# A change to a kernel

A Trainium2 kernel in raw Bass. Each change is traced through the code before it is run; then its result is given, and at the end why.

## The inputs

From the reference program:

~~~python
D_MODEL = 1024
BATCH = 1
SEQ = 256
DEPTH = 2
HEAD_DIM = 64
EPS = 1e-6
SWA_Q_HEADS = 8
SWA_KV_HEADS = 2
SWA_GROUP = SWA_Q_HEADS // SWA_KV_HEADS
WINDOW = 128
BLOCK = 128
SWA_WIDTH = SWA_Q_HEADS * HEAD_DIM
KV_WIDTH = SWA_KV_HEADS * HEAD_DIM
SSM_WIDTH = D_MODEL // 2
SSM_GROUP_CH = 16
SSM_GROUPS = SSM_WIDTH // SSM_GROUP_CH
SSM_STATE = 64
DT_MIN = 0.001
DT_MAX = 0.1
EVEN_IN = SWA_WIDTH + 2 * KV_WIDTH + SSM_WIDTH
EVEN_MIX = SWA_WIDTH + SSM_WIDTH
SB_HEADS = D_MODEL // HEAD_DIM
SB_WIDTH = SB_HEADS * HEAD_DIM
SB_BLOCK = 128
D_FF = -(-8 * D_MODEL // (3 * 256)) * 256
N_EVEN = (DEPTH + 1) // 2
N_ODD = DEPTH // 2
DEPTH_2 = 1
GLA_HEADS = 4
GLA_DK = 64
GLA_DV = 128
GLA_LOWRANK = 16
GLA_TAU = 16.0
GLA_CHUNK = 64
MOBA_HEADS = 8
MOBA_DH = 64
MOBA_BLOCK = 256
MOBA_TOPK = 3
MOBA_QCHUNK = 128
REL_BUCKETS = 32
REL_MAX_DIST = 128
MEM_LEN = 256
MEM_HEADS = 4
MEM_DH = 128
N_GROUPS = 4
EXPERTS_PER_GROUP = 8
N_EXPERTS = N_GROUPS * EXPERTS_PER_GROUP
def setup_inputs(seed=0):
    out = dict(first_inputs(seed))
    for name, value in second_inputs(seed + 1).items():
        if name != "x":
            out[name + "_2"] = value
    return out
def setup_inputs(seed=0):
    import zlib
    import numpy as np
    out = dict(_drawn_inputs(seed))
    spreads = {}
    factors = {'even_norm': 3.682,
     'q_norm': 5.761,
     'k_norm': 8.0,
     'sinks': 4.31,
     'ssm_a_re': 56.502,
     'ssm_c_im': 2.692,
     'ssm_b_glu': 8.0,
     'odd_norm': 2.729,
     'g_mem_2': 8.0,
     'g_mix_2': 3.109,
     'b_alpha_2': 3.601,
     'g_gla_head_2': 3.69,
     'g_cross_2': 8.0,
     'b_router_group_2': 28.896,
     'b_router_expert_2': 57.288,
     'g_final_2': 8.057,
     'g_moe_2': 8.0,
     'w_router_group_2': 2.77,
     'w_router_expert_2': 2.835}
    for name, (base, spread) in spreads.items():
        noise = np.random.default_rng([zlib.crc32(name.encode()), seed]).standard_normal(out[name].shape)
        drawn = base * np.exp(spread * noise) if base else spread * noise
        out[name] = __import__('jax').numpy.asarray(drawn.astype(out[name].dtype))
    for name, factor in factors.items():
        out[name] = (out[name] * factor).astype(out[name].dtype)
    return out
~~~

## The kernel

This version passes the check below. Parts that the changes do not touch are left out, as marked.

~~~python
from contextlib import ExitStack
import math
import numpy as np
import concourse.bass as bass
from concourse import mybir
F32 = mybir.dt.float32
F32R = mybir.dt.float32r
I32 = mybir.dt.int32
U32 = mybir.dt.uint32
ALU = mybir.AluOpType
ACT = mybir.ActivationFunctionType
AX = mybir.AxisListType
P = 128
T = 256
# ... lines 15 to 21 left out
CHUNK = 4
CHUNKS = T // CHUNK
D_FF = 2816
REL_BUCKETS, REL_MAX_DIST = 32, 128
GLA_HEADS, GLA_CHUNK, GLA_TAU = 4, 64, 16.0
MOBA_HEADS = 8
MEM_HEADS = 4
N_GROUPS, PER_GROUP, N_EXPERTS, D_EXPERT = 4, 8, 32, 512
OFF_QG, OFF_KG, OFF_VG, OFF_RG, OFF_ALR = 0, 256, 512, 1024, 1536
OFF_QM, OFF_KM, OFF_VM, OFF_ZG, OFF_ZM = 1552, 2064, 2576, 3088, 4112
SLABS = 12
RING = 6
HI_SLABS = 4
PIECE = 2048
UNIT = 256
FFN_UNITS = D_FF // UNIT
LOOP_UNITS = 4
LOOP_PIECES = 3 * LOOP_UNITS
SLOTS = 32
TEAM = P // SLOTS
TEAMS = N_EXPERTS // TEAM
TEAM_PIECES = TEAM * 6
EXTRA = 10
EXPERT_SLAB = (7, 2, 3, 6, 4, 5, 10, 11, 8, 0, 9, 1)
STREAM = [("u", 2), ("kv", 1), ("q", 2), ("glu", 1), ("even_out_b", 2), ("even_out_a", 2), ("ffn0", 3 * FFN_UNITS),
          ("odd_q0", 2), ("odd_k0", 2), ("odd_v0", 2), ("odd_q1", 2), ("odd_k1", 2), ("odd_v1", 2),
          ("odd_out", 4), ("ffn1", 3 * FFN_UNITS),
          ("g_q", 1), ("g_k", 1), ("g_v", 2), ("g_r", 2), ("m_q", 2), ("m_k", 2), ("m_v", 2),
          ("z", 8), ("proj_g", 2), ("proj_m", 2), ("mix_out", 4),
          ("mem_k", 2), ("c_q", 2), ("mem_v", 2), ("c_out", 2), ("moe", TEAMS * TEAM_PIECES)]
FIRST_PIECE = {}
_n = 0
for _name, _count in STREAM:
    FIRST_PIECE[_name] = _n
    _n += _count
SPLIT_NAMES = (["ffn0"] + [f"odd_{c}{half}" for half in range(2) for c in "qkv"]
               + ["odd_out", "ffn1", "g_q", "g_k", "g_v", "g_r", "m_q", "m_k", "m_v", "z", "proj_g", "proj_m", "mix_out",
                  "mem_k", "c_q", "mem_v", "c_out"])
SPLIT_TILES = ["swa_o", "sb0_o", "sb1_o", "moba_o", "g_oT", "c_o"]
SPLIT_PIECES = [FIRST_PIECE[name] + i for name in SPLIT_NAMES for i in range(dict(STREAM)[name])]
SPLIT_NO = {k: h for h, k in enumerate(SPLIT_PIECES)}
SPLIT_NORMS = (1, 2, 3, 4, 5, 6)
PAIR_BANKS = {("odd_q0", 0): 6, ("odd_q0", 1): 7, ("g_q", 0): 6, ("g_k", 0): 7, ("c_q", 0): 6, ("c_q", 1): 7}
OUT_HI_SLABS = {SLABS - HI_SLABS + SPLIT_NO[FIRST_PIECE["c_out"] + i] % HI_SLABS: i for i in range(2)}
EXPERT_FREE = [None if slab == 7 else FIRST_PIECE["c_q"] + 2 if slab == 6 else
               FIRST_PIECE["c_out"] + OUT_HI_SLABS[slab] + 1 if slab in OUT_HI_SLABS else
               FIRST_PIECE["mem_v"] + 2 if slab >= 8 else
               max(k for k in range(FIRST_PIECE["moe"]) if k % RING == slab) + 1 for slab in EXPERT_SLAB]
VA = ["v", "a"]
ATTENTION = [("_s", ["v"] * 8), ("_pt", VA * 4), ("_o", ["v", "a"])]
def attention_tiles(name):
    return [(name + part, who) for part, who in ATTENTION]
TILE_PLAN = ([("cols", ["v"]), ("norm0", VA * 2), ("u", ["a"] * 2), ("ssm_c", ["v"] * 2), ("kv", ["a"]),
              ("ssm_w", ["a"] * 8), ("q", ["a"]), ("ssm_k", ["a"]), ("q", ["a"]), ("swa_qT", ["a"] * 2), ("swa_kT", ["a"]),
              ("swa_s", ["v"] * 8)]
             + [("glu", ["a"] * 2), ("swa_pt", VA * 4), ("swa_o", ["v"] * 2), ("norm1", ["v"] * 4), ("norm2", ["v"] * 4), ("odd_q0", ["v"] * 2), ("odd_k0", ["v"] * 2), ("sb0_s", ["v"] * 8), ("odd_v0", VA),
                ("odd_q1", ["v"] * 2), ("odd_k1", ["v"] * 2), ("sb0_pt", VA * 4), ("sb0_o", ["v"] * 2), ("sb1_s", ["v"] * 8), ("odd_v1", VA),
# ... lines 79 to 87 stand in the diff
                ("router", ["v"] * 2), ("rank", ["v"])])
TILE_NO, TILE_WHO, TILE_COUNT = {}, [], {}
for _name, _who in TILE_PLAN:
    for _w in _who:
        _i = TILE_COUNT.get(_name, 0)
        TILE_NO[(_name, _i)] = len(TILE_WHO)
        TILE_COUNT[_name] = _i + 1
        TILE_WHO.append(_w)
ROW_NORM = {0: 0, 1: 8, 2: 16, 3: 24, 4: 32, 6: 40, 7: 48, 5: 56}
ROW_LOADS, MISC_LOADS = 18, 9
RESIDUAL_NO = {"even_out": 0, "ffn0": 1, "odd_out": 2, "ffn1": 3, "mix_out": 4, "c_out": 5, "moe": 6}
ROW_D, ROW_BGLU, ROW_BALPHA, ROW_QN, ROW_KN, ROW_ARE, ROW_AIM, ROW_FINAL, ROWS = 64, 68, 72, 74, 75, 76, 92, 108, 116
ROW_MOE, COLS = ROWS, ROWS + KT
ROUTE_FILLERS = 22, 6
GLU_FILLERS = 56
FILLERS = {}
RAW_NORMS = (1, 2, 3, 4)
RESIDUALS_BEFORE = {1: 1, 2: 2, 3: 3, 4: 4, 6: 5, 7: 6, 8: 7}
def bucket_ranges():
    n = np.arange(T)
    exact = REL_BUCKETS // 2
    nf = np.maximum(n, 1).astype(np.float32)
    large = exact + (np.log(nf / exact) / math.log(REL_MAX_DIST / exact) * (REL_BUCKETS - exact)).astype(np.int32)
    b = np.where(n < exact, n, np.minimum(large, REL_BUCKETS - 1))
    return [(int(k), int(n[b == k].min()), int(n[b == k].max())) for k in np.unique(b)]
class Order:
    def __init__(self, engine, sem):
        self.engine, self.sem, self.count = engine, sem, 0
    def mark(self, instruction):
        self.count += 1
        instruction.then_inc(self.sem, 1)
        return self.count
    def done(self, instruction):
        self.engine.wait_ge(self.sem, self.mark(instruction))
def build(nc, a, out):
    with ExitStack() as ctx:
        def sb(name, shape, dt=F32):
            return ctx.enter_context(nc.sbuf_tensor(name, shape, dt))
        def sb_over(name, shape, first, floats):
            return nc.alloc_sbuf_tensor_at(name, shape, F32R, offset=first + 4 * floats)
        def next_byte():
            return -(-nc.sbuf_base // 32) * 32
        def sem(name):
            return ctx.enter_context(nc.semaphore(name))
        ring_byte = next_byte()
        ring = sb("ring", [P, SLABS, PIECE])
        X = sb("X", [P, 2, D])
        XN = sb("XN", [P, 2, D])
        HT_byte = next_byte()
        HT = sb("HT", [P, KT, T])
        MT_byte = next_byte()
        MT = sb("MT", [P, KT, T])
        ident = sb("ident", [P, P])
        cols = sb("cols", [P, COLS])
        fixed = sb("fixed", [P, 2304])
        mask_swa, mask_sb, scan_heads = (fixed[:, 384 * i:384 * (i + 1)] for i in range(3))
        scan_chunks = fixed[:, 1152:1152 + T]
# ... lines 145 to 206 left out
        m_q, m_k, m_v = at(3072, 4, T), at(4096, 4, T), at(5120, 2, 512)
        g_la, g_b, g_d1, g_d2 = at(6144, 2, T), at(6656, 2, T), at(7168, 2, T), at(7680, 2, T)
        g_x = [at(8192 + 512 * i, 2, T) for i in range(4)]
        g_kl, g_att, g_st, g_o = at(10240, 2, T), at(10752, 2, 4, P), at(11776, 2, 3, P), at(12544, 2, 4, P)
        g_gain = at(13568, 512)
        alrT = at(14080, T)
        S2, PT2 = at(6144, 8, 384), at(9216, 8, 384)
        g_osq = at(14336, 2, 4, P)
        sig = [at(c, 2, T) for c in (15360, 15872, 0, 512, 1024, 1536, 2048, 2560)]
# ... lines 216 to 237 left out
        earlier, ones, slot_no = at(4736, P), at(4864, P), at(4992, TEAM, SLOTS)
# ... lines 239 to 245 left out
        BT = XN[:, :, :].rearrange("p a (h k) -> p (a h) k", k=T)
        ps = ctx.enter_context(nc.psum_tensor("ps", [P, 8, 512], F32))
# ... lines 248 to 257 left out
        bias_stored, bias_loaded = sem("bias_stored"), sem("bias_loaded")
# ... lines 259 to 287 left out
        scored, expd, probs = sem("scores_ready"), sem("exp_ready"), sem("probs_ready")
        gla_y, gla_l, gla_d, gla_e, gla_in = (sem("gla_gate_arg"), sem("gla_log"), sem("gla_decay_args"),
# ... lines 290 to 332 left out
        def wait_all_emptied(eng, name):
            n = TILE_COUNT[name]
            for i in range(max(0, n - 2), n):
                wait_emptied(eng, name, i)
        def over_teams(eng, first, team, lower=None, peel=False):
# ... lines 338 to 356 left out
        ATT = {"moba": 0, "c": 1}
        block = ctx.enter_context(nc.Block())
        @block.sync
        def _(sp):
# ... lines 361 to 494 left out
            for name, off, n in (("g_q", OFF_QG, 1), ("g_k", OFF_KG, 1), ("g_v", OFF_VG, 2), ("g_r", OFF_RG, 2),
                                 ("m_q", OFF_QM, 2), ("m_k", OFF_KM, 2), ("m_v", OFF_VM, 2), ("z", OFF_ZG, 8)):
# ... lines 497 to 510 left out
        def _(pool):
# ... lines 512 to 573 left out
            pool.dma_start(BT, bass.AP(bias_dram.tensor, offset=P - 1, ap=[[383, P], [P * 384, 8], [1, T]]))\
                .then_inc(bias_loaded, 16)
# ... lines 576 to 587 left out
        def _(act):
# ... lines 589 to 621 left out
            def softmax_exp(name, S, heads, spans, scale=1.0):
                act.wait_ge(scored, ATT[name] + 1)
                for k, (c0, c1) in enumerate(spans):
                    for h in range(heads):
                        i = k * heads + h
                        ins = act.activation(S[:, h, c0:c1], S[:, h, c0:c1], ACT.Exp, bias=sm[:, 16 + i:17 + i],
                                             scale=scale, accum_out=sm[:, 32 + i:33 + i])
                return ins
# ... lines 630 to 822 left out
                    act.activation(four(S1, part), four(S1, part), ACT.Exp).then_inc(sb_expd, 1)
                if half == 0:
                    piece_hi_part("odd_v1", 1)
                pt_odd(name, A1, 384)
                for i in range(2):
                    out_hi_part(name + "_o", i, 4 * half + 2 * i)
                if half == 0:
                    for n in (0, 1):
                        piece_hi_part("odd_out", n)
            for n in range(3):
                piece_hi_part("ffn1", n)
            norm_columns_split(3)
            norm_sq(3, X)
            piece_hi_part("ffn1", 3)
            glu(1)
            piece_hi_part("g_q", 0)
            piece_hi_part("g_k", 0)
            piece_hi_part("g_v", 0)
            norm_columns_split(4)
            norm_sq(4, X)
            act.wait_ge(normed, 10)
            def empty_scaled(name, i, dst):
                b = full_tile(act, name, i)
                for tb in range(2):
                    ins = act.activation(dst[:, tb, 256 * i:256 * i + 256], b[:, tb * 256:tb * 256 + 256], ACT.Copy,
                                         scale=ms[:, 26 + tb:27 + tb])
                ins.then_inc(emptied["a"], 1)
            piece_hi_part("g_v", 1)
            piece_hi_part("g_r", 0)
            piece_hi_part("g_r", 1)
            for name, dst, later in (("g_v", g_v, "m_q"), ("g_r", g_r, "m_k")):
                for i in range(2):
                    empty_scaled(name, i, dst)
                    piece_hi_part(later, i)
            wait_emptied(act, "g_r", 1)
            act.activation(at(14336, 2, 512), g_r, ACT.Sigmoid).then_inc(r_sig, 1)
            for later in ("m_v", "z"):
                for i in range(2):
                    piece_hi_part(later, i)
            for i in range(2):
                empty_scaled("m_v", i, m_v)
                piece_hi_part("z", 2 + i)
            act.wait_ge(gla_y, 1)
            o.done(act.activation(g_d1, g_la, ACT.Abs))
            o.done(act.activation(g_d1, g_d1, ACT.Exp, scale=-1.0))
            act.activation(g_d2, g_d1, ACT.Ln, bias=one[:, 0:1]).then_inc(gla_l, 1)
            act.wait_ge(gla_d, 1)
            act.activation(g_x[0], g_d1, ACT.Exp, scale=1.0 / GLA_TAU)
            act.activation(g_x[1], g_d1, ACT.Exp, scale=-1.0 / GLA_TAU)
            act.activation(g_x[2], g_d2, ACT.Exp, scale=1.0 / GLA_TAU)
            act.activation(ssm[:, 21, 0:8], g_b.rearrange("p a (n c) -> p (a n) c", c=GLA_CHUNK)[:, :, GLA_CHUNK - 1],
                           ACT.Exp, scale=1.0 / GLA_TAU)
            act.activation(g_x[3], g_b, ACT.Exp, scale=1.0 / GLA_TAU).then_inc(gla_e, 1)
            def gates(tiles):
                for i in tiles:
                    wait_emptied(act, "z", i)
# ... lines 879 to 892 stand in the diff
                out_hi_part("moba_o", i, 4 + 2 * i)
# ... lines 894 to 900 stand in the diff
            norm_sq(5, mem_raw)
            def merged_hi(i):
                act.wait_ge(summed, i + 1)
                act.activation(HT_hi[:, 2 * i:2 * i + 2, :], HT[:, 2 * i:2 * i + 2, :], ACT.Copy).then_inc(summed_hi, 1)
            piece_hi_part("mix_out", 0)
            piece_hi_part("mix_out", 1)
            merged_hi(0)
            merged_hi(1)
            piece_hi_part("mix_out", 2)
            merged_hi(2)
            merged_hi(3)
            piece_hi_part("mix_out", 3)
            piece_hi_part("mem_k", 0)
            norm_columns_split(5, HTm_hi)
            piece_hi_part("mem_k", 1)
            piece_hi_part("c_q", 0)
            norm_sq(6, X)
            piece_hi_part("c_q", 1)
            empty("mem_k", 1, c_k[:, 2:4, :], 2)
            norm_columns_split(6)
            for i in range(2):
                piece_hi_part("mem_v", i)
            empty("c_q", 1, c_q[:, 2:4, :], 2)
            piece_hi_part("c_out", 0)
            softmax_exp("c", S3, 4, ((0, T), (T, 2 * T)), scale=float(P) ** -0.5).then_inc(expd, 1)
            empty("mem_v", 1, c_v[:, :, 256:512], 2)
            pt_odd("c", PT3, 512, 4)
            piece_hi_part("c_out", 1)
            for i in range(2):
                out_hi_part("c_o", i, 2 * i)
            norm_sq(7, X)
            norm_columns(7)
            act.wait_ge(rt_root, 1)
            for tb in range(2):
                act.activation(XN[:, tb, :].rearrange("p (k c) -> p c k", k=KT),
                               X[:, tb, :].rearrange("p (c k) -> p c k", k=KT), ACT.Copy,
                               scale=ms[:, 32 + tb:33 + tb]).then_inc(normed, 1)
            act.wait_ge(rt_arg, 1)
            for tb in range(2):
                q = rt[:, 128 * tb:128 * tb + 128]
                act.activation(q[:, 88:92], q[:, 32:36], ACT.Exp, bias=q[:, 93:94], accum_out=q[:, 92:93])
                act.activation(q[:, 94:95], q[:, 120:121], ACT.Exp).then_inc(rt_exp, 1)
            def gathered(g):
                act.wait_ge(m_gathered, g * 2 + 1)
                for kt in range(4):
                    act.activation(mGT[:, kt, :], ps[:, 0, kt * P:(kt + 1) * P], ACT.Copy,
                                   scale=moe_gain[:, kt:kt + 1]).then_inc(m_gt["a"], 1)
            def turned(g):
                act.wait_ge(m_turned, g + 1)
                act.activation(mSWT, ps[:, 6, 0:T], ACT.Copy).then_inc(m_swt, 1)
            def first(g):
                gathered(g)
                turned(g)
            def team(g, it, look):
                act.wait_ge(m_gate, g + 1)
                act.activation(mE, ps[:, 2, :], ACT.Sigmoid).then_inc(m_sig, 1)
# ... lines 957 to 976 left out
        def _(pe):
# ... lines 978 to 1140 left out
            def feature_major_split(name, count, hi=HT_hi, lo=HT_lo, first=0, after=None):
                for i in range(first, first + count):
                    wh, wl = split_piece(FIRST_PIECE[name] + i, KT)
                    b = open_tile(pe, name, i)
                    for f in range(2):
                        for kt in range(KT):
                            if after and i == first and f == kt % 2 == 0:
                                wait_emptied(pe, after, kt // 2)
                            c = slice(f * P, (f + 1) * P)
                            ins = three_passes(b[:, f * T:(f + 1) * T], (wh[:, kt, c], wl[:, kt, c]),
                                               (hi[:, kt, :], lo[:, kt, :]), kt == 0, kt == KT - 1)
                            if i > first and f == kt == 0:
                                ins.then_inc(piece_used, 1)
                    ins.then_inc(bank_full, 1)
                pe.wait_ge(bank_full, full_count(name, first + count - 1))
                pe.nop().then_inc(piece_used, 1)
# ... lines 1157 to 1217 left out
            def scores(name, q, k, heads=range(8)):
                for h in heads:
                    b = open_tile(pe, name + "_s", h)
                    pe.matmul(b[:, 0:T], q(h)[:, P:T], k(h)[:, 0:T], start=True, stop=True)
                    pe.matmul(b[:, T:384], q(h)[:, 0:P], k(h)[:, 0:P], start=True, stop=True).then_inc(bank_full, 1)
# ... lines 1223 to 1314 left out
            scores("swa", lambda h: swa_qT[64 * (h % 2):64 * (h % 2) + 64, h // 2, :],
                   lambda h: swa_kT[64 * (h % 2):64 * (h % 2) + 64, h // 4, :])
            for _ in range(GLU_FILLERS):
                pe.transpose(ps[:, 7, 0:P], ident[:, :], ident[:, :])
            pe.wait_ge(s_yT, 2)
            feature_major("glu", 1, uT, 4)
            for half in range(2):
                turn_probs("swa", S0, (swa_probs, half + 1), range(4 * half, 4 * half + 4))
            pe.wait_ge(s_mixin, 1)
            output_part("even_out_b", (0,), 2, 2, 1)
            weighted_values("swa", PT0, lambda h, kb: qkv[:, kb, 640 + 64 * (h // 4):704 + 64 * (h // 4)])
            pe.wait_ge(s_mixin, 2)
            even_lo_of = lambda kt: even_lo[:, kt if kt < 4 else kt - 2, :]
            output_part_split("even_out_b", (1,), 3, 2, 1, MT_hi, even_lo_of)
            wait_all_emptied(pe, "swa_o")
            output_part_split("even_out_a", range(2), 0, 2, 1, MT_hi, even_lo_of)
            norm(1, wait=False, closes="even_out")
            glu(0)
            norm(2, wait=False, closes="ffn0")
            feature_major_pair(2, (("odd_q0", 0), ("odd_q0", 1)))
            spread_roots(2)
            feature_major_split("odd_k0", 2)
            for half in range(2):
                name = f"sb{half}"
                wait_all_emptied(pe, f"odd_q{half}")
                wait_all_emptied(pe, f"odd_k{half}")
                scores(name, lambda h: oq[64 * (h % 2):64 * (h % 2) + 64, 4 * half + h // 2, :],
                       lambda h: ok[64 * (h % 2):64 * (h % 2) + 64, 4 * half + h // 2, :])
                token_major_split(f"odd_v{half}", 2)
                if half == 0:
                    feature_major_split("odd_q1", 2)
                    feature_major_split("odd_k1", 2)
                else:
                    output_part_split("odd_out", range(2), 0, 0, 3, MT_hi, odd_lo_of)
                for part in range(2):
                    turn_probs(name, S1, (sb_expd, 2 * half + part + 1), range(4 * part, 4 * part + 4))
                wait_all_emptied(pe, f"odd_v{half}")
                weighted_values(name, A1, lambda h, kb: ov[:, kb, 512 * half + 64 * h:512 * half + 64 * h + 64])
                if half == 0:
                    wait_all_emptied(pe, name + "_o")
            output_part_split("odd_out", range(2, 4), 2, 0, 3, MT_hi, odd_lo_of, tiles="sb1_o")
            norm(3, wait=False, closes="odd_out")
            glu(1)
            norm(4, wait=False, closes="ffn1")
            feature_major_pair(4, (("g_q", 0), ("g_k", 0)))
            spread_roots(4)
            token_major_split("g_v", 2)
            token_major_split("g_r", 2)
            b = open_tile(pe, "g_alr", 0)
            for part in (HT_hi, HT_lo):
                for kt in range(KT):
                    ins = pe.matmul(b[0:16, 0:T], alr_w[:, kt, :], part[:, kt, :].bitcast(F32),
                                    start=(part is HT_hi and kt == 0), stop=(part is HT_lo and kt == KT - 1))
            ins.then_inc(bank_full, 1)
            wait_emptied(pe, "g_alr", 0)
            b = open_tile(pe, "g_a", 0)
            for hp in range(2):
                ins = pe.matmul(b[:, hp * T:(hp + 1) * T], alpha_w[:, hp * P:(hp + 1) * P], alrT[0:16, :],
                                start=True, stop=True)
            ins.then_inc(bank_full, 1)
# ... lines 1375 to 1381 stand in the diff
                for hp in range(2):
                    ins = pe.transpose(b[:, tb * T + hp * P:tb * T + (hp + 1) * P], g_x[2][:, hp, tb * P:(tb + 1) * P],
                                       ident[:, :])
            ins.then_inc(bank_full, 1)
            for odd in range(2):
                b = open_tile(pe, "g_att", odd)
                r = slice(64 * odd, 64 * odd + 64)
                for tb in range(2):
                    for hp in range(2):
                        c = (2 * tb + hp) * P
                        ins = pe.matmul(b[:, c:c + P], g_x[1][r, hp, tb * P:(tb + 1) * P],
                                        g_x[0][r, hp, tb * P:(tb + 1) * P], start=True, stop=True)
                ins.then_inc(bank_full, 1)
            wait_emptied(pe, "g_kT", 0)
            for t, chunks in enumerate(((0, 2), (1,))):
                b = open_tile(pe, "g_kv", t)
                c0 = GLA_CHUNK * t
                for hp, n in ((hp, n) for hp in range(2) for n in chunks):
                    col = hp * 256 + (n // 2) * P
                    for hh in range(2):
                        h = 2 * hp + hh
                        ins = pe.matmul(b[64 * hh:64 * hh + 64, col:col + P],
                                        g_kl[c0:c0 + 64, n // 2, 64 * h:64 * h + 64],
# ... lines 1405 to 1410 stand in the diff
                b = open_tile(pe, "g_o", odd)
                for tb, hp in ((tb, hp) for tb in range(2) for hp in range(2)):
                    h, hh, c = 2 * hp + odd, 64 * odd, (2 * tb + hp) * P
                    pe.matmul(b[:, c:c + P], g_att[:, tb, h, :], g_v[:, tb, h * P:(h + 1) * P],
                              start=True, stop=False, skip_group_check=True)
                    for e in range(2):
                        n = 2 * tb + e
                        if n:
                            ins = pe.matmul(b[64 * e:64 * e + 64, c:c + P],
                                            g_x[3][hh:hh + 64, hp, 64 * n:64 * n + 64],
# ... lines 1421 to 1429 stand in the diff
            for i in range(2):
                b = open_tile(pe, "g_oT", i)
                for hh in range(2):
                    for tb in range(2):
                        ins = pe.transpose(b[:, hh * T + tb * P:hh * T + (tb + 1) * P], g_o[:, tb, 2 * i + hh, :],
                                           ident[:, :])
                ins.then_inc(bank_full, 1)
            feature_major_split("z", 2, first=6)
            wait_all_emptied(pe, "g_oT")
            projection_split("proj_g", MT_hi[:, 0:4, :], mixer_lo[:, 0:4, :])
            wait_all_emptied(pe, "moba_o")
            projection_split("proj_m", MT_hi[:, 4:8, :], mixer_lo[:, 4:8, :])
            output_part_split("mix_out", range(3), 0, 0, 3, HT_hi, lambda kt: HT_lo[:, kt, :], merged)
            norm(5, wait=False)
            output_part_split("mix_out", range(3, 4), 3, 0, 3, HT_hi, lambda kt: HT_lo[:, kt, :], merged)
            output_done("mix_out")
            feature_major_split("mem_k", 2, HTm_hi, HTm_lo, after="norm5")
            norm(6, wait=False)
            feature_major_pair(6, (("c_q", 0), ("c_q", 1)))
            for name in ("mem_k", "c_q"):
                wait_all_emptied(pe, name)
            for h in range(MEM_HEADS):
                b = open_tile(pe, "c_s", h)
                for tb in range(2):
                    ins = pe.matmul(b[:, tb * T:(tb + 1) * T], c_q[:, h, tb * P:(tb + 1) * P], c_k[:, h, :],
                                    start=True, stop=True)
                ins.then_inc(bank_full, 1)
            token_major_split("mem_v", 2, HTm_hi, HTm_lo)
            pe.wait_ge(probs, 2)
            for h in range(MEM_HEADS):
                b = open_tile(pe, "c_pt", h)
                for kb in range(2):
                    for tb in range(2):
                        ins = pe.transpose(b[:, kb * T + tb * P:kb * T + (tb + 1) * P],
                                           S3[:, h, tb * T + kb * P:tb * T + (kb + 1) * P], ident[:, :])
                ins.then_inc(bank_full, 1)
            wait_all_emptied(pe, "mem_v")
            for t in range(2):
                b = open_tile(pe, "c_o", t)
                for hh in range(2):
                    h = 2 * t + hh
                    wait_emptied(pe, "c_pt", h)
                    for kb in range(2):
                        ins = pe.matmul(b[:, hh * T:(hh + 1) * T], c_v[:, kb, h * P:(h + 1) * P],
                                        PT3[:, h, kb * T:(kb + 1) * T], start=(kb == 0), stop=(kb == 1))
                ins.then_inc(bank_full, 1)
            output_part_split("c_out", range(2), 0, 0, 1, MT_hi, lambda kt: c_lo[:, kt, :], tiles="c_o")
            norm(7, wait=False, closes="c_out")
            logits = [open_tile(pe, "router", tb)[:, 0:36] for tb in range(2)]
            for kt in range(KT):
                if kt % 2 == 0:
                    wait_emptied(pe, "norm7", kt // 2)
                for tb in range(2):
                    ins = pe.matmul(logits[tb], HT[:, kt, tb * P:(tb + 1) * P], router_w[:, kt, :],
                                    start=(kt == 0), stop=(kt == KT - 1))
                    if kt == KT - 1:
# ... lines 1486 to 1613 left out
        def _(ve):
# ... lines 1615 to 1671 left out
            def masked_scores(name, S, mask, heads=range(8)):
                for h in heads:
                    b = full_tile(ve, name + "_s", h)
                    parts = mask(h)
                    for c0, c1, m in parts:
                        ins = ve.tensor_tensor(S[:, h, c0:c1], b[:, c0:c1], m, ALU.add)
                    ins.then_inc(emptied["v"], 1)
                ve.wait_ge(emptied["v"], emptied_count(name + "_s", heads[-1])[1])
            def maxima(S, heads, spans, scale=1.0, sink=None):
                n = heads * len(spans)
                for k, (c0, c1) in enumerate(spans):
                    c = o.mark(ve.tensor_reduce(sm[:, k * heads:(k + 1) * heads], S[:, :, c0:c1], AX.X, ALU.max))
                ve.wait_ge(v_order, c)
                if sink is not None:
                    o.done(ve.tensor_tensor(sm[:, 0:n], sm[:, 0:n], sink, ALU.max))
                c = o.mark(ve.tensor_scalar(sm[:, 16:16 + n], sm[:, 0:n], -scale, None, ALU.mult))
                if sink is not None:
                    c = o.mark(ve.tensor_tensor(sm[:, 64:64 + n], sink, sm[:, 0:n], ALU.subtract))
                ve.wait_ge(v_order, c)
                ve.nop().then_inc(scored, 1)
            def normalise(S, heads, spans, count, sink=False):
                ve.wait_ge(expd, count)
                n = heads * len(spans)
                if sink:
                    o.done(ve.tensor_tensor(sm[:, 32:32 + n], sm[:, 32:32 + n], sm[:, 48:48 + n], ALU.add))
                o.done(ve.reciprocal(sm[:, 80:80 + n], sm[:, 32:32 + n]))
                for k, (c0, c1) in enumerate(spans):
                    r = sm[:, 80 + k * heads:80 + (k + 1) * heads].unsqueeze(2).to_broadcast([P, heads, c1 - c0])
                    ins = ve.tensor_tensor(S[:, :, c0:c1], S[:, :, c0:c1], r, ALU.mult)
                ins.then_inc(probs, 1)
# ... lines 1702 to 1714 left out
            def piece_lo_part(name, n, it=None):
                k = FIRST_PIECE[name] + n
                h = SPLIT_NO[k]
                ve.wait_ge(hi_made, h + 1 if it is None else it * LOOP_PIECES + (h + 1))
                ve.tensor_tensor(piece_lo[k % RING][:, :], ring[:, k % RING, :],
                                 piece_hi[:, h % HI_SLABS, :].bitcast(F32), ALU.subtract).then_inc(split, 1)
# ... lines 1721 to 1930 left out
            spans = ((0, T), (T, 384))
            by_half = lambda v, half: v.rearrange("p (k h) -> p k h", k=2)[:, :, 4 * half:4 * half + 4]
            def local_maxima(half):
                m, neg, gap, sink = (by_half(v, half) for v in (sm[:, 0:16], sm[:, 16:32], sm[:, 64:80], sinks[:, :]))
                for k, (c0, c1) in enumerate(spans):
# ... lines 1936 to 1942 left out
            def local_normalise(half):
# ... lines 1944 to 1947 left out
                for k, (c0, c1) in enumerate(spans):
                    S = S0[:, 4 * half:4 * half + 4, c0:c1]
# ... lines 1950 to 1955 left out
            masked_scores("swa", S0, local, range(4))
# ... lines 1957 to 1960 left out
            masked_scores("swa", S0, local, range(4, 8))
# ... lines 1962 to 2012 left out
            for half in range(2):
                name = f"sb{half}"
                for part in range(2):
                    masked_scores(name, S1, lambda h: [(0, 384, mask_sb[:, :])], range(4 * part, 4 * part + 4))
# ... lines 2017 to 2026 left out
                for part in range(2):
                    S, A, R = (flat(v[:, 4 * part:4 * part + 4, :]) for v in (S1, A1, R1))
# ... lines 2029 to 2054 left out
            glu(1)
            piece_lo_part("g_q", 0)
            piece_lo_part("g_k", 0)
            add_residual(3)
            norm_columns_split(4)
            norm(4, X)
            def by_root(name, i, dst, scale=1.0):
                b = full_tile(ve, name, i).rearrange("p (a t) -> p a t", a=2)
                ve.scalar_tensor_tensor(dst, b, scale, roots[4][1].unsqueeze(1).to_broadcast([P, 2, T]), ALU.mult, ALU.mult)\
                    .then_inc(emptied["v"], 1)
            piece_lo_part("g_v", 0)
            keep_roots(4)
            by_root("g_q", 0, g_q, 0.125)
            piece_lo_part("g_v", 1)
            by_root("g_k", 0, g_k)
            o.mark(ve.memset(g_att, 0.0))
            for name in ("g_r", "m_q"):
                for i in range(2):
                    piece_lo_part(name, i)
            b = full_tile(ve, "g_alr", 0)
            ve.tensor_tensor(alrT[0:16, :], b[0:16, 0:T], roots[4][1][0:16, :], ALU.mult).then_inc(emptied["v"], 1)
            b = full_tile(ve, "g_a", 0)
            for hp in range(2):
                ins = ve.tensor_scalar(g_la[:, hp, :], b[:, hp * T:(hp + 1) * T],
                                       cols[:, ROW_BALPHA + hp:ROW_BALPHA + hp + 1], None, ALU.add)
            ins.then_inc(emptied["v"], 1)
            wait_emptied(ve, "g_a", 0)
            ve.nop().then_inc(gla_y, 1)
            for i in range(2):
                piece_lo_part("m_k", i)
            ve.wait_ge(r_sig, 1)
            re = at(14336, 2, 512)
            c = o.mark(ve.tensor_tensor(re, re, g_r, ALU.mult))
            for i in range(2):
                by_root("m_q", i, m_q[:, 2 * i:2 * i + 2, :], 0.125)
            for i in range(2):
                piece_lo_part("m_v", i)
            for i in range(2):
                by_root("m_k", i, m_k[:, 2 * i:2 * i + 2, :])
            for i in range(4):
                piece_lo_part("z", i)
            ve.wait_ge(gla_l, 1)
            fl = lambda v: v.rearrange("p a b -> p (a b)")
            o.done(ve.scalar_tensor_tensor(fl(g_la), fl(g_la), 0.0, fl(g_d2), ALU.min, ALU.subtract))
            for hp in range(2):
                c = o.mark(ve.tensor_tensor_scan(g_b[:, hp, :], scan_chunks[:, :], g_la[:, hp, :], 0.0,
                                                 ALU.mult, ALU.add))
            ve.wait_ge(v_order, c)
            ch = lambda v: v.rearrange("p a (n c) -> p (a n) c", c=GLA_CHUNK)
            mid = ch(g_b)[:, :, GLA_CHUNK // 2 - 1:GLA_CHUNK // 2].to_broadcast([P, 8, GLA_CHUNK])
            end = ch(g_b)[:, :, GLA_CHUNK - 1:GLA_CHUNK].to_broadcast([P, 8, GLA_CHUNK])
            ve.tensor_tensor(ch(g_d1), ch(g_b), mid, ALU.subtract)
            ve.tensor_tensor(ch(g_d2), end, ch(g_b), ALU.subtract).then_inc(gla_d, 1)
            for i in range(2):
                by_root("z", i, sig[i])
            ve.wait_ge(gla_e, 1)
            wait_emptied(ve, "g_k", 0)
# ... lines 2112 to 2117 stand in the diff
                b = full_tile(ve, "g_att", odd)
                for tb, hp in ((tb, hp) for tb in range(2) for hp in range(2)):
                    c = (2 * tb + hp) * P
                    ins = ve.copy_predicated(g_att[:, tb, 2 * hp + odd, :], causal[:, :], b[:, c:c + P])
                ins.then_inc(emptied["v"], 1)
            b1 = full_tile(ve, "g_kv", 1)
            b02 = bank("g_kv", 0)
            for hp in range(2):
                o.done(ve.tensor_copy(g_st[:, hp, 0, :], b02[:, hp * 256:hp * 256 + P]))
                ins = ve.scalar_tensor_tensor(g_st[:, hp, 1, :], g_st[:, hp, 0, :],
                                              ssm[:, 21, 4 * hp + 1:4 * hp + 2], b1[:, hp * 256:hp * 256 + P],
                                              ALU.mult, ALU.add)
                o.done(ins)
            for hp in range(2):
                ve.scalar_tensor_tensor(g_st[:, hp, 2, :], g_st[:, hp, 1, :], ssm[:, 21, 4 * hp + 2:4 * hp + 3],
                                        b02[:, hp * 256 + P:hp * 256 + 2 * P], ALU.mult, ALU.add)\
# ... lines 2134 to 2139 stand in the diff
            for tb in range(2):
                o.mark(ve.tensor_tensor(gsq[:, tb], g_o[:, tb], g_o[:, tb], ALU.mult))
            ve.wait_ge(v_order, o.count)
            for tb in range(2):
# ... lines 2144 to 2159 stand in the diff
            ve.wait_ge(v_order, o.count)
            ve.wait_ge(gain_loaded, 16)
            for tb in range(2):
                o.mark(ve.tensor_tensor(g_o[:, tb], g_o[:, tb], gg, ALU.mult))
# ... lines 2164 to 2172 stand in the diff
                out_lo_part("moba_o", i, 4 + 2 * i, mixer_lo[:, 4 + 2 * i:6 + 2 * i, :])
            for i in range(2):
                out_lo_part("g_oT", i, 2 * i, mixer_lo[:, 2 * i:2 * i + 2, :])
            piece_lo_part("proj_g", 0)
            piece_lo_part("proj_g", 1)
            by_root("z", 6, sig[6])
            piece_lo_part("proj_m", 0)
            by_root("z", 7, sig[7])
            piece_lo_part("proj_m", 1)
            for i in range(4):
                b = full_tile(ve, "proj_g", i).rearrange("p (a b) -> p a b", a=2)
                ve.wait_ge(z_sig, i + 1)
                ve.tensor_tensor(HT[:, 2 * i:2 * i + 2, :], b, sig[i], ALU.mult).then_inc(emptied["v"], 1)
                if i == 2:
                    piece_lo_part("mix_out", 0)
            wait_emptied(ve, "proj_g", 3)
            piece_lo_part("mix_out", 1)
            for i in range(4):
                b = full_tile(ve, "proj_m", i).rearrange("p (a b) -> p a b", a=2)
                t = ptmp[:, i % 2, :].rearrange("p (a b) -> p a b", a=2)
                ve.wait_ge(z_sig, i + 5)
                ve.tensor_tensor(t, b, sig[4 + i], ALU.mult).then_inc(emptied["v"], 1)
                wait_emptied(ve, "proj_m", i)
                h = HT[:, 2 * i:2 * i + 2, :]
                ve.tensor_tensor(h, h, t, ALU.add).then_inc(summed, 1)
                ve.wait_ge(summed_hi, i + 1)
                ve.tensor_tensor(HT_lo[:, 2 * i:2 * i + 2, :], h, HT_hi[:, 2 * i:2 * i + 2, :].bitcast(F32), ALU.subtract)\
                    .then_inc(merged, 1)
                if i == 2:
                    piece_lo_part("mix_out", 2)
            norm(5, mem_raw)
            piece_lo_part("mix_out", 3)
            piece_lo_part("mem_k", 0)
            norm_columns_split(5, HTm_hi, HTm_lo)
            piece_lo_part("mem_k", 1)
            add_residual(4)
            piece_lo_part("c_q", 0)
            norm(6, X)
            piece_lo_part("c_q", 1)
            empty("mem_k", 0, c_k[:, 0:2, :], 2)
            norm_columns_split(6)
            for i in range(2):
                piece_lo_part("mem_v", i)
            empty("c_q", 0, c_q[:, 0:2, :], 2)
            for h in range(MEM_HEADS):
                empty("c_s", h, S3[:, h, :])
            wait_emptied(ve, "c_s", 3)
            spans = ((0, T), (T, 2 * T))
            maxima(S3, 4, spans, scale=float(P) ** -0.5)
            empty("mem_v", 0, c_v[:, :, 0:256], 2)
            piece_lo_part("c_out", 0)
            normalise(S3, 4, spans, 2)
            pt_even("c", PT3, 512, 4)
            for i in range(2):
                out_lo_part("c_o", i, 2 * i, c_lo[:, 2 * i:2 * i + 2, :])
            piece_lo_part("c_out", 1)
# ... lines 2229 to 2374 left out
~~~

## The check

Each version is built for the chip and then run in the instruction-level simulator with its race detector on. The run must end, and the outputs must be finite and agree with the reference within bounds. A version can fail by a data race, a semaphore race, a deadlock, NaN or inf, wrong values, a read of memory that it has not written, or a refusal by the build. The simulator fills memory that was never written with NaN and refuses most reads of bytes that still belong to an earlier tile. The race detector takes semaphore waits and drains, with what follows from them, as order. Queue order serves between TensorE's matmuls and transposes, except in the row-tile case below; on another engine it does not order a compute instruction's write after an earlier compute instruction's read, whatever the distance. It also counts as data races, when nothing orders them, two engines on one PSUM bank and 32-partition quadrant, reads included; two matmuls from different row tiles of one tiling mode into one bank and quadrant; and two Pool instructions in which different Q7 cores both read or both write the same 16 partitions, the cores being counted from each operand's start partition. A wait on an engine's compute instruction covers its earlier compute instructions. Most reads of SBUF or PSUM bytes last written under another tensor's name are refused, padding included.

## Change 1, to the kernel above

~~~diff
--- before.py
+++ after.py
@@ -79,9 +79,9 @@
                 ("sb1_pt", VA * 4), ("sb1_o", ["v"] * 2)]
              + [("norm3", ["v"] * 4), ("norm4", ["v"] * 4),
                 ("g_q", ["v"]), ("g_k", ["v"]), ("g_v", ["a"] * 2), ("g_r", ["a"] * 2), ("g_alr", ["v"]),
-                ("g_a", ["v"]), ("m_q", ["v"] * 2), ("m_k", ["v"] * 2), ("m_v", ["a"] * 2), ("z", ["v"] * 2),
-                ("g_kT", ["v"]), ("g_att", ["v"] * 2), ("g_kv", ["v"] * 2), ("g_o", ["a"] * 2)]
-             + [("moba_s", ["v"] * 8), ("z", ["v"] * 4), ("moba_pt", VA * 4), ("moba_o", ["v"] * 2),
+                ("g_a", ["v"]), ("m_q", ["v"] * 2), ("m_k", ["v"] * 2), ("m_v", ["a"] * 2), ("z", ["v"] * 3),
+                ("g_kT", ["v"]), ("g_att", ["v"] * 2), ("g_kv", ["v"] * 2), ("z", ["v"])]
+             + [("moba_s", ["v"] * 8), ("g_o", ["a"] * 2), ("z", ["v"] * 2), ("moba_pt", VA * 4), ("moba_o", ["v"] * 2),
                 ("g_oT", ["v"] * 2), ("z", ["v"] * 2), ("proj_g", ["v"] * 4), ("proj_m", ["v"] * 4),
                 ("norm5", ["v"] * 4), ("mem_k", VA), ("norm6", ["v"] * 4), ("c_q", VA),
                 ("c_s", ["v"] * 4), ("mem_v", VA), ("c_pt", VA * 2), ("c_o", ["v"] * 2), ("norm7", VA * 2),
@@ -879,14 +879,14 @@
                     act.activation(sig[i], sig[i], ACT.Sigmoid).then_inc(z_sig, 1)
                     if i < 4:
                         piece_hi_part("z", 4 + i)
-            gates((0, 1))
+            gates((0, 1, 2, 3))
+            softmax_exp("moba", S2, 8, ((0, T), (T, 384))).then_inc(expd, 1)
             for odd in range(2):
                 b = full_tile(act, "g_o", odd).rearrange("p (b h v) -> p b h v", b=2, h=2)
                 for tb in range(2):
                     ins = act.activation(g_o[:, tb, odd::2, :], b[:, tb], ACT.Copy)
                 ins.then_inc(emptied["a"], 1)
-            softmax_exp("moba", S2, 8, ((0, T), (T, 384))).then_inc(expd, 1)
-            gates((2, 3, 4, 5))
+            gates((4,))
             pt_odd("moba", PT2, 384)
             piece_hi_part("proj_g", 0)
             for i in range(2):
@@ -894,7 +894,7 @@
             for i in range(2):
                 out_hi_part("g_oT", i, 2 * i)
             piece_hi_part("proj_g", 1)
-            gates((6,))
+            gates((5, 6))
             piece_hi_part("proj_m", 0)
             gates((7,))
             piece_hi_part("proj_m", 1)
@@ -1375,7 +1375,7 @@
             feature_major_split("m_q", 2)
             feature_major_split("m_k", 2)
             token_major_split("m_v", 2)
-            feature_major_split("z", 2)
+            feature_major_split("z", 3)
             pe.wait_ge(gla_in, 1)
             b = open_tile(pe, "g_kT", 0)
             for tb in range(2):
@@ -1405,6 +1405,9 @@
                                         g_v[c0:c0 + 64, n // 2, h * P:(h + 1) * P], start=True, stop=True,
                                         skip_group_check=True)
                 ins.then_inc(bank_full, 1)
+            feature_major_split("z", 1, first=3)
+            scores("moba", lambda h: m_q[64 * (h % 2):64 * (h % 2) + 64, h // 2, :],
+                   lambda h: m_k[64 * (h % 2):64 * (h % 2) + 64, h // 2, :])
             pe.wait_ge(gla_st, 1)
             wait_all_emptied(pe, "g_att")
             for odd in range(2):
@@ -1421,9 +1424,7 @@
                                             g_st[hh:hh + 64, hp, n - 1, :], start=False, stop=True,
                                             skip_group_check=True)
                 ins.then_inc(bank_full, 1)
-            scores("moba", lambda h: m_q[64 * (h % 2):64 * (h % 2) + 64, h // 2, :],
-                   lambda h: m_k[64 * (h % 2):64 * (h % 2) + 64, h // 2, :])
-            feature_major_split("z", 4, first=2)
+            feature_major_split("z", 2, first=4)
             turn_probs("moba", S2, (probs, 1))
             weighted_values("moba", PT2, lambda h, kb: m_v[:, kb, 64 * h:64 * h + 64])
             pe.wait_ge(gla_out, 1)
@@ -2112,6 +2113,8 @@
             for x, s in zip(g_x, (g_q, g_k, g_k, g_q)):
                 ins = ve.tensor_tensor(x, x, s, ALU.mult)
             ins.then_inc(gla_in, 1)
+            ve.wait_ge(gla_in, 1)
+            by_root("z", 2, sig[2])
             empty("g_kT", 0, g_kl, 2)
             ve.wait_ge(v_order, o.count)
             for odd in range(2):
@@ -2134,6 +2137,13 @@
                     .then_inc(emptied["v"], 1)
             wait_emptied(ve, "g_kv", 1)
             ve.nop().then_inc(gla_st, 1)
+            by_root("z", 3, sig[3])
+            ve.wait_ge(bias_loaded, 16)
+            masked_scores("moba", S2, lambda h: [(0, T, BT[:, h, :]), (T, 384, BT[:, h, P:T])])
+            maxima(S2, 8, spans)
+            for i in range(4, 6):
+                piece_lo_part("z", i)
+            normalise(S2, 8, spans, 1)
             wait_emptied(ve, "g_o", 1)
             gg = g_gain.rearrange("p (h v) -> p h v", h=4)
             gsq = arena[:, 9216:10240].rearrange("p (b h v) -> p b h v", b=2, h=4)
@@ -2144,16 +2154,8 @@
                 o.mark(ve.tensor_reduce(sm[:, 100 + 4 * tb:104 + 4 * tb], gsq[:, tb], AX.X, ALU.add))
             ve.wait_ge(v_order, o.count)
             ve.tensor_scalar(sm[:, 100:108], sm[:, 100:108], 1.0 / P, None, ALU.mult).then_inc(head_sq, 1)
-            ve.wait_ge(bias_loaded, 16)
-            masked_scores("moba", S2, lambda h: [(0, T, BT[:, h, :]), (T, 384, BT[:, h, P:T])])
-            maxima(S2, 8, spans)
-            for i in range(4, 6):
-                piece_lo_part("z", i)
             ve.wait_ge(head_sq, 1)
             rsqrt(sm[:, 100:108], sm[:, 140:148])
-            for i in (2, 3):
-                by_root("z", i, sig[i])
-            normalise(S2, 8, spans, 1)
             for tb in range(2):
                 r = sm[:, 140 + 4 * tb:144 + 4 * tb].unsqueeze(2).to_broadcast([P, 4, P])
                 o.mark(ve.tensor_tensor(g_o[:, tb], g_o[:, tb], r, ALU.mult))
@@ -2164,9 +2166,9 @@
             ve.wait_ge(v_order, o.count)
             ve.tensor_tensor(g_o.rearrange("p b h v -> p b (h v)"), g_o.rearrange("p b h v -> p b (h v)"), re,
                              ALU.mult).then_inc(gla_out, 1)
-            for i in range(4, 6):
-                by_root("z", i, sig[i])
+            by_root("z", 4, sig[4])
             piece_lo_part("z", 6)
+            by_root("z", 5, sig[5])
             pt_even("moba", PT2, 384)
             piece_lo_part("z", 7)
             for i in range(2):
~~~

### Trace

1. Hunks in order.
 - Plan: `z` goes from 2+4+2 to 3+1+2+2. `g_o` moves behind `moba_s`.
 - Scalar: gates 0-3, then `softmax_exp`, then the `g_o` copies, then gate 4.
 - Scalar: gate 5 moves next to gate 6, after the `g_oT` hi parts.
 - PE: three `z` tiles before `g_kT`.
 - PE: `z` 3 and the eight `moba_s` tiles now precede `pe.wait_ge(gla_st, 1)`.
 - PE: the old `scores` call is removed after `g_o`, and `z` 4-5 stay there.
 - Vector: a wait on `gla_in`, then `z` 2 into `sig[2]`.
 - Vector: after `gla_st`, `z` 3, the masked scores into `S2`, `maxima`, lo pieces 4-5 and `normalise`.
 - Vector: the same block is removed further down, and `z` 4, lo piece 6, `z` 5 are interleaved.

2. Does the plan agree with the issue orders? The new plan reads z0 z1 z2 g_kT g_att0 g_att1 g_kv0 g_kv1 z3 moba_s0..7 g_o0 g_o1 z4 z5 moba_pt. PE opens exactly that order. Vector empties z0, z1, z2, g_kT, g_att 0-1, g_kv 0-1, z3, moba_s 0-7, z4, z5, and Scalar empties `g_o`. The total of `z` is still 8, so the counts agree.

3. `sig[2]` is `at(0, 2, T)`, and `g_q` probably lies there, though its definition is left out. The last printed Vector read of `g_q` is in the loop that ends `ins.then_inc(gla_in, 1)`. The added `ve.wait_ge(gla_in, 1)` orders those reads before the write. `sig[3]` at 512 comes later still. `sig[4]` and `sig[5]` are written after `wait_emptied(ve, "g_o", 1)`, which follows PE's last use of `g_v`.

4. Does the early `S2` write hit live gate data? `S2` covers 6144 to 9216: `g_la`, `g_b`, `g_d1`, `g_d2`, `g_x[0]` and `g_x[1]`. PE reads `g_x[0]` and `g_x[1]` only for `g_att`, whose `bank_full` Vector waits for in `full_tile(ve, "g_att", odd)`. Scalar's reads end with `gla_e`, which Vector awaited. PE's later `g_o` reads `g_x[3]`, at 9728 to 10240, plus `g_att`, `g_st` and `g_v`, all outside `S2`.

5. `gsq` (9216 to 10240) overlaps `g_x[3]` and `PT2`. It is written after `g_o` is emptied, hence after PE's reads. Scalar writes `PT2` only after gate 4, which waits for a Vector instruction later than `gla_out`. The `sm` columns 0-96 of the softmax and 100-107, 140-147 of the gains do not meet.

6. Deadlock? Scalar gates 0-3 need z3 emptied, and PE issues z3 before it waits on `gla_st`. `softmax_exp` needs `scored`, which needs `moba_s`, also issued before that wait. `normalise` needs `expd`, which comes before Scalar turns to `g_o`. PE's `g_o` needs `gla_st`, already raised by then. Gate 4 needs z4, issued ahead of `turn_probs`. Gates 5-6 come after `piece_hi_part("proj_g", 1)`, so Vector's `by_root("z", 6, ...)` can be reached. No cycle appears.

7. Which order did the old place of `scores` supply? Formerly every `moba_s` followed `pe.wait_ge(gla_st, 1)`. That semaphore is raised after `wait_emptied(ve, "g_kv", 1)`, so all Vector reads of the `g_kv` banks were over. Now z3 and `moba_s` have only the per-tile emptied counts.

8. Are those counts exact for `g_kv`? Vector's second loop runs for hp 0 and 1, and each `scalar_tensor_tensor` reads `b02[:, hp * 256 + P:hp * 256 + 2 * P]` and ends `.then_inc(emptied["v"], 1)`. `b02` is the bank of `g_kv` 0.
 - hp=0 reads columns 128-255, then increments. By the plan that is the count for `g_kv` 0.
 - hp=1 reads columns 384-511 of the same bank, then increments. That is the count for `g_kv` 1.

 So the count that says `g_kv` 0 is empty arrives while one more read of its bank is still to come.

9. Who reopens that bank first? The body of `open_tile` and the bank rule are left out. If banks rotate over eight, with g_kv0 as offset 0, then g_kv1 is 1, z3 is 2, moba_s0 is 3 and moba_s5 is 8. So moba_s5 takes the bank of g_kv0. A shorter rotation only brings the reuse forward, to an earlier tile that is also before `gla_st`. In the earlier order offset 8 was moba_s4, behind `gla_st`.

10. Does another wait cover the hp=1 read before moba_s5? moba_s0..4 wait at most for z1, z2, g_kT, g_att0 and g_att1, all earlier counts. moba_s5 waits for g_kv0, met by hp=0. moba_s6 is the first to need the hp=1 count, and comes too late. z3's pieces were split before `gla_l`. The `pe.wait_ge(bank_full, ...)` closing `feature_major_split` concerns PE's own counts. Nothing printed orders the hp=1 read before moba_s5's matmuls.

11. Do the bytes meet? `scores` writes columns 0-255 and 256-383, while hp=1 reads 384-511. The columns are disjoint. But the Trainium skill's PSUM page says that collisions are by bank and quadrant rather than by address, with disjoint columns measured to collide. Both instructions span all 128 partitions, and the check counts such a pair as a race.

12. Could timing save it? z3 is 48 matmuls or more, so PE probably reaches moba_s5 late. The detector takes waits as order, and elapsed time is not a wait.

13. Remaining places, briefly. In the old code `g_o` followed `gla_st`, so that wait hid the early increment. `g_o` 0 and 1 now reuse banks of moba_s0 and moba_s1, emptied by full single reads. z4 and z5 follow likewise.

14. Weighing: layout, counts and progress hold. The one open pair is PE's moba_s write against Vector's last read of the g_kv0 bank. It rests on `open_tile` waiting only for the count of the bank's previous tile, which is unseen but is the natural reading of the emptied scheme. The forecast is a data race by PSUM bank conflict.

Verdict before the run: it fails with a data race (chance of passing: 25 in 100).

### Result

The version failed with a data race.

~~~text
PsumBankConflict: PSUM bank conflict (core 0): PE WRITE(ps) and the earlier DVE READ(ps) both use PSUM bank 0, partitions 0-31, and nothing orders them: the earlier instruction is DVE instruction #625 and engine PE is only synchronized with DVE instructions through #624.
Prior Instruction I-9947 : DVE TensorScalarPtr out=[dt.float32@arena_set+12416:[[17424, 128], [1, 128]]] in=[dt.float32@arena_set+12288:[[17424, 128], [1, 128]], dt.float32@ssm_set+342:[[384, 128], [1, 1]], dt.float32@ps_set+384:[[4096, 128], [1, 128]]] op0=AluOpType.mult reverse0=False op1=AluOpType.add reverse1=False apply_transpose=False is_tensor_scalar_addr=False is_scalar_tensor_tensor=True is_tensor_tensor_scan=False negate_second_output=False  update:S[vector_emptied]++1
Current Instruction I-6625 :  PE Matmult wait:S[vector_emptied]>=88 out=[dt.float32@ps_set:[[4096, 128], [1, 256]]] in=[dt.float32@arena_set+1119232:[[17424, 64], [1, 256]], dt.float32@arena_set+1118336:[[17424, 64], [1, 128]]] start_tensor_calc=True stop_tensor_calc=True tile_size=(64, 128) tile_position=(64, 0) 
~~~

## Trying a fix

Step 8 found this fault: DVE #625 is its hp=1 read, and PE's count of 88 reaches only #624. The operand addresses make the writer moba_s1, not step 9's moba_s5. PE needs the g_kv 1 count before `scores`; one wait there covers every moba_s tile.

~~~diff
--- before.py
+++ after.py
@@ -1407,4 +1407,5 @@
                 ins.then_inc(bank_full, 1)
             feature_major_split("z", 1, first=3)
+            wait_emptied(pe, "g_kv", 1)
             scores("moba", lambda h: m_q[64 * (h % 2):64 * (h % 2) + 64, h // 2, :],
                    lambda h: m_k[64 * (h % 2):64 * (h % 2) + 64, h // 2, :])
~~~

The wait asks for count 89, raised by the hp=1 instruction itself, so both last reads of bank 0 precede every `moba_s` write. Vector reaches that count using only tiles that PE has already issued, so no cycle arises. `z` 3 stays ahead of the wait; its bank is likely neither g_kv bank. The remaining risk is a second fault in left-out code, such as the bias load's own waits or the ring's counts. Chance of passing: 85 in 100.

The patched version passed the check.

The pass confirms that a wait for the `g_kv` 1 count orders Vector's last read of that bank before the `moba_s` writes; the patched version was not run on a chip. It cures the fault and keeps the new order. `moba_s` 0 now waits as well, giving up its possible overlap with Vector's second `hp` loop. The counts could be mended at that loop instead, raising both only after the `hp=1` read; that was not run.

## Why change 1 failed

The check's text asks for an order between two engines on one PSUM bank and quadrant, and the Trainium skill's PSUM page reports VectorE reads and TensorE writes colliding even at disjoint columns, with error 1004. Before the change, `pe.wait_ge(gla_st, 1)` ahead of `scores` hid the early count. A chip is harmed if the two overlap in time; that was not run.

The trace in hindsight. Step 8 decided it: the `hp=0` increment counts as `g_kv` 0 emptied while the `hp=1` read is pending.

Steps 9, 10 and 13 worked from a guessed rotation over eight, `open_tile` being left out; step 9 did allow a shorter one. In the plan `moba_s` 1 stands four tiles after `g_kv` 0, and the distances below take that for the rotation.
- Step 10, "moba_s0..4 wait at most for": false; `moba_s` 1 waits for the `g_kv` 0 count.
- Step 10, "moba_s6 is the first to need the hp=1 count": with reuse at distance four it is `moba_s` 2, so `moba_s` 5 is ordered.
- Step 10, "moba_s5 waits for g_kv0": at distance four it waits for the `moba_s` 1 count.
- Step 13, "reuse banks of moba_s0 and moba_s1": at distance four they are `moba_s` 4 and 5.
- Step 13, "emptied by full single reads": false; `masked_scores` reads each `moba_s` tile in two parts, columns 0-255 and 256-383, and only the second read carries the increment, so the count is still raised by the last read.

Step 3's place for `g_q` rested on left-out lines. The result settles the doubt in step 14: the opening wait covered only the count raised by the `hp=0` read.

To carry over. When PE work moves ahead of a semaphore wait, check for each PSUM bank it reopens that the per-tile emptied count is raised by the last read of that bank or by a later compute instruction of the same engine, or that another wait or a drain covers that read, since the old wait may have covered a count raised too early.
